# A change to a kernel

A Trainium2 kernel in raw Bass. Each change is traced through the code before it is run; then its result is given, and at the end why.

## The inputs

From the reference program:

~~~python
D_MODEL = 1024
BATCH = 1
SEQ = 1024
DEPTH = 2
GDN_HEADS = 4
GDN_HEAD_DIM = 128
GDN_WIDTH = GDN_HEADS * GDN_HEAD_DIM
GDN_CHUNK = 64
SHORT_CONV = 4
SSD_HEADS = 8
SSD_HEAD_DIM = 64
SSD_WIDTH = SSD_HEADS * SSD_HEAD_DIM
SSD_GROUPS = 2
SSD_STATE = 128
SSD_CHUNK = 64
SSD_XBC = SSD_WIDTH + 2 * SSD_GROUPS * SSD_STATE
HY_SPLITS = (GDN_WIDTH, GDN_WIDTH, GDN_WIDTH, GDN_WIDTH, GDN_HEADS, GDN_HEADS, SSD_WIDTH, SSD_XBC, SSD_HEADS)
HY_IN = sum(HY_SPLITS)
HY_OUT = GDN_WIDTH + SSD_WIDTH
NSA_HEADS = 16
NSA_KV_GROUPS = 2
NSA_HEAD_DIM = 64
NSA_KV = NSA_KV_GROUPS * NSA_HEAD_DIM
CMP_BLOCK = 32
CMP_STRIDE = 16
CMP_HIDDEN = 256
SEL_BLOCK = 64
SEL_TOPK = 6
WINDOW = 512
Q_BLOCK = 64
NSA_SPLITS = (NSA_HEADS * NSA_HEAD_DIM,) + (NSA_KV,) * 6 + (3 * NSA_HEADS,)
NSA_IN = sum(NSA_SPLITS)
NSA_OUT = NSA_HEADS * NSA_HEAD_DIM
D_FF = 256 * ((8 * D_MODEL // 3 + 255) // 256)
FFN_CONV = 3
EPS = 1e-6
SEL_FORCE = 1e9
kernel_name = 'hybrid_gdn_ssd_nsa_convffn'
~~~

The reference program's inputs, by name, type and shape:

~~~text
x: float32 [1, 1024, 1024]
norm_mix: float32 [2, 1024]
norm_ffn: float32 [2, 1024]
norm_final: float32 [1024]
hy_w_in: float32 [1, 1024, 3600]
gdn_conv: float32 [1, 4, 1536]
gdn_a_log: float32 [1, 4]
gdn_dt_bias: float32 [1, 4]
gdn_norm: float32 [1, 128]
ssd_conv: float32 [1, 4, 1024]
ssd_conv_bias: float32 [1, 1024]
ssd_a_log: float32 [1, 8]
ssd_dt_bias: float32 [1, 8]
ssd_d: float32 [1, 8]
ssd_norm: float32 [1, 512]
hy_w_out: float32 [1, 1024, 1024]
nsa_w_in: float32 [1, 1024, 1840]
cmp_pos_k: float32 [1, 32, 64]
cmp_w1_k: float32 [1, 2048, 256]
cmp_w2_k: float32 [1, 256, 64]
cmp_pos_v: float32 [1, 32, 64]
cmp_w1_v: float32 [1, 2048, 256]
cmp_w2_v: float32 [1, 256, 64]
nsa_w_out: float32 [1, 1024, 1024]
ffn_w_up: float32 [2, 1024, 5632]
ffn_conv: float32 [2, 3, 5632]
ffn_conv_bias: float32 [2, 5632]
ffn_w_down: float32 [2, 2816, 1024]
~~~

## The kernel

This version passes the check below. Parts that the changes do not touch are left out, as marked.

~~~python
import concourse.bass as bass
from concourse import mybir
from contextlib import ExitStack
def hybrid_nsa_program(nc, x, norm_mix, norm_ffn, norm_final, hy_w_in, gdn_conv, gdn_a_log, gdn_dt_bias,
                       gdn_norm, ssd_conv, ssd_conv_bias, ssd_a_log, ssd_dt_bias, ssd_d, ssd_norm, hy_w_out,
                       nsa_w_in, cmp_pos_k, cmp_w1_k, cmp_w2_k, cmp_pos_v, cmp_w1_v, cmp_w2_v, nsa_w_out,
                       ffn_w_up, ffn_conv, ffn_conv_bias, ffn_w_down, out):
    f32, f32r, i32 = mybir.dt.float32, mybir.dt.float32r, mybir.dt.int32
    ALU, ACT, AX = mybir.AluOpType, mybir.ActivationFunctionType, mybir.AxisListType
    P = 128
    SEQ, DM = x.shape[1], x.shape[2]
    MT = DM // P
    TT = SEQ // P
    HALF = 512
# ... lines 15 to 18 left out
    FT = DFF // P
    GROUPS = [(0, 8), (8, 7), (15, 7)]
    H16, DH, JH, NG = 16, 64, 8, 2
    NC = (SEQ - 32) // 16 + 1
    NB = SEQ // 64
# ... lines 24 to 26 left out
    C_FBIAS = C_FCONV + 6 * 2 * FT
# ... lines 28 to 34 left out
    with ctx:
        def sb(name, shape, dt=f32):
# ... lines 37 to 39 left out
        with nc.sbuf_tensor("YH", [P, MT, SEQ], f32r) as YH, nc.sbuf_tensor("YL", [P, MT, SEQ], f32r) as YL:
            pass
        Z = sb("Z", [P, 2 * MT, SEQ])
# ... lines 43 to 46 left out
        with nc.sbuf_tensor("SRX", [P, 2, SEQ], f32) as SRX:
            pass
        WL = sb("WL", [P, 2, MT, P], f32r)
        with nc.sbuf_tensor("MH", [P, 8, SEQ], f32r) as MH, nc.sbuf_tensor("ML", [P, 8, SEQ], f32r) as ML:
            pass
        X = sb("X", [P, 19, SEQ])
        XF = X[:, :, :].rearrange("p m n -> p (m n)")
        PTF = sb("PTF", [P, C_POS + 32])
        IDENT, ONES = sb("IDENT", [P, P]), sb("ONES", [P, P])
# ... lines 56 to 61 left out
        SMF = SM[:, :, :].rearrange("p k n -> p (k n)")
        GATE = SMF[:, 384:768].rearrange("p (c n) -> p c n", c=TT)
        BB = SMF[:, 0:2 * TT * NB].rearrange("p (i b) -> p i b", b=NB)
# ... lines 65 to 67 left out
        STAT = sb("STAT", [P, 3, 8])
        QSC = sb("QSC", [P, MT])
        CST = sb("CST", [P, 2, 3, JH])
        ZF = Z[:, :, :].rearrange("p m n -> p (m n)")
        KS2, KW2 = (14, 15), (16, 17)
        W1 = [ZF[:, i * 4096:(i + 1) * 4096].rearrange("p (l n) -> p l n", l=16) for i in range(2)]
        KV2 = [Z[:, 8 + 2 * i:10 + 2 * i, :] for i in range(2)]
        BLK = [ZF[:, (12 + 2 * i) * SEQ:(12 + 2 * i) * SEQ + 16 * NG * NC].rearrange("p (l g n) -> p l g n", l=16, g=NG)
               for i in range(2)]
        H1 = X[:, 9, 0:4 * NG * NC].rearrange("p (f n) -> p f n", f=4)
        KCM = X[:, 18, 0:NG * NC].rearrange("p (g n) -> p g n", g=NG)
        VCM = X[0:NC, 18, 128:256].rearrange("p (g n) -> p g n", g=NG)
        NDC = ZF[:, 0:TT * NC].rearrange("p (c n) -> p c n", c=TT)
        TRI = ZF[:, 2320:2320 + NB * NB].rearrange("p (i j) -> p i j", i=NB)
        NDW, NDB = X[:, 18, 256:896], ZF[:, 2944:2944 + SEQ]
        IMPP = ZF[:, 640:640 + 16 * 65].rearrange("p (i n) -> p i n", i=16)
# ... lines 84 to 94 stand in the diff
        OPENING = JH // 2
        cmp_order = [(2, g * JH, qt) for g in range(NG) for qt in (7,0,6,1,5,2,4,3)]
        waiting, steps = [], [(1, 2 * m, (7,0,6,1,5,2,4,3)[0]) for m in range(OPENING)]
        for i, step in enumerate(cmp_order):
            steps.append(step)
            if i >= 1:
                waiting += [(1, step[1] + 2 * m, step[2]) for m in range(JH // 2)]
            if i == TT - 1:
                group_done = len(steps)
            for j in range(3):
# ... lines 105 to 111 stand in the diff
        SELECTED = len(steps)
        couples = [(g, c, TT - 1 - c) for g in range(NG) for c in range(TT // 2)]
        steps += [(0, g * JH + 2 * m, qt) for g, qa, qb in couples for m in range(JH // 2) for qt in (qb, qa)]
        PER_COUPLE = JH
        cmp_no = [sum(1 for st in steps[:p] if st[0] == 2) for p in range(len(steps) + 1)]
        def keys_of(qt, b):
            return (0, qt + 1) if b == 0 else (max(qt - 4, 0), min(qt, 4) + 1)
# ... lines 119 to 130 stand in the diff
        GWR = SMF[:, 0:MT * 48].rearrange("p (k n) -> p k n", k=MT)
        XI = SMF[:, 9 * 96:9 * 96 + 2 * P].rearrange("p (a n) -> p a n", a=2).bitcast(i32)
        PS = ctx.enter_context(nc.psum_tensor("PS", [P, 8, HALF], f32))
        PSF = PS[:, :, :].rearrange("p b n -> p (b n)")
        def ps_pair(a):
            return PSF[:, (4 + 2 * a) * HALF:(6 + 2 * a) * HALF]
        def X2(ap, k):
            return ap[:, k * SEQ:(k + 1) * SEQ]
        def out_tile(k):
            return 8 + k
        def gemm_ps(slot):
            return PSF[:, slot * 1024:slot * 1024 + 1024]
        xt_scratch = nc.dram_tensor("xt_scratch", [P, MT * SEQ], f32).ap()
# ... lines 144 to 163 left out
             "w_ready xd_ready xe_ready btok_sb y_done yb_ready st_ready hd_ready hs_ready zb_act gn_sq "
             "gn_ss gn_rt gn_done os_hi").split()]
        (f_tap, f_tap2, f_silu, f_mid, f_hi, f_lo, h_chain) = [sem("ffn_" + n) for n in "tap tap2 silu mid hi lo h_chain".split()]
        (n_half, v_t, v_sb, k2_loaded, w1_loaded, w2_loaded, blk_ready, h1_ready, h1_sb, kv_ready, kv_sb, slopes_ready,
         ndc_ready, c_sub, c_mul, imp_c, gate_e, gate_ready, gt_ready, gt_sb,
         bb_ready) = [sem("nsa_" + n) for n in (
# ... lines 170 to 178 stand in the diff
        BETA, GAM, EGT, EL, EGL, DTT, GG = (small(k) for k in range(7))
        T0_, T1_, T2_, T3_ = (small(k) for k in range(7, 11))
        BEG = small(11, GH)
        GP = X[:, 17, 0:TT * 16].rearrange("p (c n) -> p c n", c=TT)
        def chunk(c):
            return slice(c * P, (c + 1) * P)
# ... lines 185 to 192 left out
        for p_ in range(2):
            o_ = 8 * p_
            A_.append(HT[:, o_])
            DT_.append(HT[:, o_ + 1])
            EG_.append(HT[:, o_ + 2])
            BM_.append([HT[:, o_ + 3], HT[:, o_ + 4]])
            M_.append(HT[:, o_ + 5])
            MT_.append(HT[:, o_ + 6])
            KBG_.append(HT[:, o_ + 7])
# ... lines 202 to 211 left out
        HF = H[:, :, :].rearrange("p m n -> p (m n)")
# ... lines 213 to 233 left out
        for row, src in stage_rows:
# ... lines 235 to 242 left out
        def _(sp):
# ... lines 244 to 248 left out
            def load(n, slot, src):
                if not isinstance(n, int) or n >= 2:
                    sp.wait_ge(w_split, n - 1)
                sp.dma_start(WR[:, slot, 0:src.shape[1], :], src).then_inc(w_loaded[slot], 16)
# ... lines 253 to 289 left out
            for dst, src in ((KS2, 10), (KW2, 12)):
                for g, part in enumerate((lower, upper)):
                    for half in (lower, upper):
                        sp.dma_start(X[half, dst[g], :], X[part, src, :]).then_inc(k2_loaded, 16)
            sp.wait_ge(gp_ready, 2)
            for i in range(2):
                for g, part in enumerate((lower, upper)):
                    sp.dma_start(KV2[i][lower, g, :], X[part, 8 + i, :]).then_inc(k2_loaded, 16)
                    sp.dma_start(KV2[i][upper, g, 0:SEQ - 1], X[part, 8 + i, 1:SEQ]).then_inc(k2_loaded, 16)
# ... lines 299 to 312 left out
        def _(pool):
# ... lines 314 to 429 left out
            for m in range(MT):
                for part in range(2):
                    pool.wait_ge(slopes_ready, 2 * m + part + 1)
                    pool.memset(QSC[64 * part:64 * part + 64, m:m + 1], DH ** -0.5 / slopes[2 * m + part]).then_inc(slopes_ready, 1)
# ... lines 434 to 442 left out
            pool.affine_select(out=NDW, in_=NDW, compare_op=ALU.is_gt, fill=-BIG, base=0,
                               pattern=[[1, 640]], channel_multiplier=-1).then_inc(wb_ready, 1)
# ... lines 445 to 456 left out
            pool.affine_select(out=TRI, in_=TRI, compare_op=ALU.is_gt, fill=0.0, base=0,
                               pattern=[[1, NB], [-1, NB]], channel_multiplier=0).then_inc(ndc_ready, 1)
            link(pool.memset(IMPP, 0.0))
            link(pool.iota(NDB, pattern=[[1, SEQ]], base=-(SEQ - P), channel_multiplier=-1, allow_small_or_imprecise_dtypes=True))
            link(pool.affine_select(out=NDB, in_=NDB, compare_op=ALU.is_ge, fill=-BIG, base=SEQ - P,
                                    pattern=[[-1, SEQ]], channel_multiplier=1))
            def slope_step(p):
                b, h, qt = steps[p]
                if b == 2:
                    pool.wait_ge(c_sub, cmp_no[p] + 1)
                    pool.tensor_tensor(scores_of(p), scores_of(p), SLOPE[:, h:h + JH].unsqueeze(2).broadcast_to([P, JH, NC]),
                                       ALU.mult).then_inc(c_mul, 1)
            def scale_step(p):
                b, h, qt = steps[p]
                if b == 2:
                    pool.wait_ge(imp_c, cmp_no[p] + 1)
                    pool.tensor_tensor(scores_of(p), scores_of(p), CST[:, cmp_no[p] % 2, 2, :].unsqueeze(2).broadcast_to([P, JH, NC]),
                                       ALU.mult).then_inc(scaled, 2)
                    return
                w = keys_of(qt, b)[1] * P
                pool.wait_ge(r_ready, p + 1 - cmp_no[p + 1])
# ... lines 478 to 484 stand in the diff
                if c == 0:
                    pool.wait_ge(bb_ready, NG * TT // 2)
                if c >= 2:
                    pool.wait_ge(neg_ready, 2 * (SELECTED + PER_COUPLE * (c - 1)))
                at = 0
                for qt in (qa, qb):
                    w = (qt + 1) * P
                    pool.tensor_tensor(SELB[c % 2][:, at:at + w].rearrange("p (b k) -> p b k", k=64),
                                       NDB[:, SEQ - w:SEQ].rearrange("p (b k) -> p b k", k=64),
# ... lines 494 to 507 stand in the diff
            ffn_splits(1, 3, 4 * MT)
        @block.scalar
        def _(act):
            n_chain = [0]
            def link(ins):
                n_chain[0] += 1
                ins.then_inc(act_chain, 1)
                act.wait_ge(act_chain, n_chain[0])
            def norm(r, n0=None):
# ... lines 517 to 525 left out
                act.activation(RSTD[:, :], PS[:, 4, 0:TT], ACT.Sqrt, scale=1.0 / DM, bias=EPSC[:, 0:1]).then_inc(rt_ready, 1)
            def norm_upper(r):
                for m in range(MT):
                    act.wait_ge(yf_ready, r * MT + m + 1)
                    act.activation(YH[:, m, :], X[:, 17 + m % 2, :], ACT.Copy).then_inc(yh_ready, 1)
            for dst, src in par_pieces:
                act.dma_start(dst, src).then_inc(par_loaded, 16)
            for dst, src, lo in ((ALOG, gdn_a_log, 0), (ALOG, ssd_a_log, GH), (DTB, gdn_dt_bias, 0), (DTB, ssd_dt_bias, GH)):
                n = src.shape[1]
                act.dma_start(dst[:, lo:lo + n], src[0].partition_broadcast(P)).then_inc(vec_loaded, 16)
            for half in range(2):
                act.dma_start(DSK[half * 64:half * 64 + 64, :], ssd_d[0, half::2].partition_broadcast(64), allow_slow_non_contiguous=True).then_inc(vec_loaded, 16)
            for m in range(0, MT, 2):
                act.wait_ge(xt_ready, m + 1)
                act.activation(H[:, m, :], gemm_ps(0), ACT.Copy).then_inc(xt_used, 1)
            norm(0)
            norm_upper(0)
            def conv_tap(n, tile, wcol, bcol):
                act.wait_ge(gemm_done, n + 1)
                bias = 0.0 if bcol is None else PTF[:, bcol:bcol + 1]
                act.activation(X[:, tile, :], gemm_ps(n % 2), ACT.Identity, scale=PTF[:, wcol:wcol + 1], bias=bias).then_inc(tap_ready, 1)
                act.wait_ge(psum_free, n + 1)
                act.activation(X[:, tile, :], X[:, tile, :], ACT.Silu).then_inc(conv_act, 1)
            for n in range(12):
# ... lines 550 to 557 left out
                if 3 <= n <= 10:
# ... lines 559 to 563 left out
                    act.activation(X2(HF, 4 + t % 2), ps_pair(t % 2), ACT.Sqrt, scale=s, bias=EPSC[:, 1:2] if t < 4 else EPSC[:, 0:1]).then_inc(cn_rt, 1)
            act.wait_ge(sm_v, 1)
            link(act.activation(T0_, T0_, ACT.Abs))
            act.activation(T0_, T0_, ACT.Exp, scale=-1.0).then_inc(sm_a, 1)
            act.activation(BETA[:, :, 0:GH], BETA[:, :, 0:GH], ACT.Exp, scale=-1.0).then_inc(sm_a, 1)
            act.wait_ge(vec_loaded, 96)
            act.activation(ALOG[:, :], ALOG[:, :], ACT.Exp).then_inc(sm_a, 1)
# ... lines 571 to 573 left out
            act.activation(EGT, GAM, ACT.Exp).then_inc(sm_a, 1)
            act.activation(EL, T0_, ACT.Exp).then_inc(sm_a, 1)
            act.activation(EGL, T1_, ACT.Exp).then_inc(sm_a, 1)
            def prep(c):
                p = c % 2
                act.wait_ge(dif_ready, 2 * c + 1)
                act.activation(A_[p], A_[p], ACT.Exp, scale=-1.0).then_inc(dec_ready, 1)
                act.wait_ge(dif_ready, 2 * c + 2)
                act.activation(DT_[p], DT_[p], ACT.Exp).then_inc(dec_ready, 1)
                if c >= 2:
                    act.wait_ge(u_ready, c - 1)
                act.activation(EG_[p], PS[:, 4 + 3 * p, :], ACT.Exp).then_inc(eg_ready, 1)
            prep(0)
            prep(1)
            for pair in range(TT // 2):
                for p in range(2):
                    act.wait_ge(mt0_ready, 2 * pair + p + 1)
                    act.activation(MT_[p], PS[:, 2 * p, :], ACT.Copy).then_inc(mt_ready, 1)
                for l in range(1, 7):
                    for p in range(2):
# ... lines 594 to 598 left out
                        act.activation(T1B[p], PS[:, 2 * p, :], ACT.Copy).then_inc(t1_sb, 1)
                for p in range(2):
# ... lines 601 to 603 left out
                    act.activation(NWK_[p], PS[:, 2 * p, :], ACT.Copy, scale=-1.0).then_inc(nwk_ready, 1)
                for p in range(2):
                    c = 2 * pair + p
                    act.wait_ge(o_ready, c + 1)
                    act.activation(X[:, 8:12, chunk(c)], heads4(PS[:, 1 + 2 * p, :]), ACT.Copy).then_inc(o_sb, 1)
                    if c + 2 < TT:
                        prep(c + 2)
            for h in range(GH):
# ... lines 612 to 621 left out
                act.activation(X[:, 16, :], gemm_ps(n % 2), ACT.Silu).then_inc(za_act, 1)
                act.wait_ge(on_ss, h + 1)
                act.activation(X[:, 17, :], ps_pair(h % 2), ACT.Sqrt, scale=1.0 / P, bias=EPSC[:, 0:1]).then_inc(on_rt, 1)
            for t in range(8):
                conv_tap(U_XBC + t, t, C_SCONV + 3 * 8 + t, C_SBIAS + t)
            for c in range(TT):
                act.wait_ge(sdt_raw, c + 1)
                act.activation(W8_[c % 2], W8_[c % 2], ACT.Exp).then_inc(sdt_exp, 1)
                if c >= 2:
                    act.wait_ge(y_done, c - 1)
                act.activation(EG8_[c % 2], PSF[:, 0:1024], ACT.Exp).then_inc(seg_ready, 1)
                act.wait_ge(btok_ready, c + 1)
                act.activation(BT_[c % 2][:, 0:256], PS[:, 6, 0:256], ACT.Copy).then_inc(btok_sb, 1)
            for m in range(4):
# ... lines 636 to 639 left out
                act.activation(X[:, 16 + m % 2, :], gemm_ps(n % 2), ACT.Silu).then_inc(zb_act, 1)
# ... lines 641 to 644 left out
                if m % 2 == 1:
                    g = m // 2
                    act.wait_ge(gn_ss, m + 1)
                    act.activation(X[:, 2 + g, :], ps_pair(g), ACT.Sqrt, scale=1.0 / 256, bias=EPSC[:, 0:1]).then_inc(gn_rt, 1)
            for k in range(MT):
                if k >= 4:
                    act.wait_ge(gn_done, k - 3)
                act.activation(YH[:, k, :], X[:, out_tile(k), :], ACT.Copy).then_inc(os_hi, 1)
            def ffn(l, norm_no):
# ... lines 654 to 656 left out
                for first, count in GROUPS:
                    with act.Fori(0, count) as j:
                        act.wait_ge(f_lo, j + (pairs + 1))
                        for s in range(2):
                            act.wait_ge(gemm_done, j * 2 + (n0 + s + 1))
                            tap = C_FCONV + l * 6 * FT + 2 * 2 * FT + s * FT + first
                            act.activation(X[:, 16 + s, :], gemm_ps(s), ACT.Identity, scale=PTF[:, bass.ds(j + tap, 1)],
                                           bias=PTF[:, bass.ds(j + (C_FBIAS + l * 2 * FT + s * FT + first), 1)]).then_inc(f_tap, 1)
# ... lines 665 to 667 left out
                        act.activation(MHF[:, bass.ds(j * SEQ, SEQ)], X[:, 16, :], ACT.Copy).then_inc(f_hi, 1)
# ... lines 669 to 674 left out
            for u in range(14):
                n = U_NSA + u
                act.wait_ge(gemm_done, n + 1)
                act.activation(X[:, u, 0:HALF], gemm_ps(n % 2)[:, 0:HALF], ACT.Copy, scale=QSC[:, u:u + 1] if u < MT else 1.0).then_inc(n_half, 1)
            act.wait_ge(gt_ready, 2)
            act.activation(Z[0:48, 0, :], PSF[0:48, 6 * HALF:8 * HALF], ACT.Copy).then_inc(gt_sb, 1)
            for i, t in enumerate((VS, VW)):
                act.wait_ge(v_t, i + 1)
                act.activation(X[:, t, :], gemm_ps(i), ACT.Copy).then_inc(v_sb, 1)
            act.wait_ge(gp_ready, 2)
            act.activation(GATE, PS[:, 4, 0:TT * 48].rearrange("p (c n) -> p c n", c=TT), ACT.Exp, scale=-1.0).then_inc(gate_e, 1)
            for i in range(4):
                act.wait_ge(h1_ready, i + 1)
                act.wait_ge(k2_loaded, 16 * 16)
                act.activation(H1[:, i, :], PS[:, i, 0:NG * NC], ACT.Silu).then_inc(h1_sb, 1)
            def exp_step(p):
                b, h, qt = steps[p]
                if b == 2:
                    act.wait_ge(c_mul, cmp_no[p] + 1)
# ... lines 694 to 716 stand in the diff
                act.activation(YH[:, m, :], OACC[:, m, :], ACT.Copy).then_inc(ot_hi, 1)
            ffn(1, 3)
            norm(4, U_FFN[1] + 60)
            act.wait_ge(rstd_ready, 5)
            for tt in range(TT):
                act.wait_ge(ft_ready, tt + 1)
                act.activation(X[:, tt, 0:HALF], gemm_ps(tt % 2)[:, 0:HALF], ACT.Copy, scale=RSTD[:, tt:tt + 1]).then_inc(fout_sb, 1)
        @block.vector
        def _(dve):
# ... lines 726 to 744 left out
            def norm_apply(r, wcol, y0):
                norm_factor(r)
                for m in range(MT):
                    if m >= 2:
                        dve.wait_ge(y_ready, y0 + m - 1)
                    dve.scalar_tensor_tensor(out=X[:, 17 + m % 2, :], in0=H[:, m, :], scalar=PTF[:, wcol + m:wcol + m + 1],
                                             in1=PSF[:, 4 * HALF:6 * HALF], op0=ALU.mult, op1=ALU.mult).then_inc(yf_ready, 1)
# ... lines 752 to 756 left out
            dve.tensor_copy(PTF[:, 0:C_GNORM + 1], PSF[:, 4 * HALF:4 * HALF + C_GNORM + 1]).then_inc(pt_ready, 1)
            dve.tensor_copy(PTF[:, C_POS:C_POS + 32], PSF[:, 4 * HALF + C_POS:4 * HALF + C_POS + 32]).then_inc(pt_ready, 1)
            for m in range(1, MT, 2):
                dve.wait_ge(xt_ready, m + 1)
                dve.tensor_copy(H[:, m, :], gemm_ps(1)).then_inc(xt_used_odd, 1)
# ... lines 762 to 796 left out
            dve.tensor_copy(X2(HF, 7)[0:16], PSF[0:16, 6 * HALF:8 * HALF]).then_inc(gt_sb, 1)
# ... lines 798 to 945 left out
            def residual(n0, r, last):
                for m in range(MT):
                    n = n0 + m
                    dve.wait_ge(gemm_done, n + 1)
                    dve.tensor_tensor(H[:, m, :], H[:, m, :], gemm_ps(n % 2), ALU.add).then_inc(psum_free, 1)
# ... lines 951 to 960 left out
            def ffn(l, norm_no, y0, last):
# ... lines 962 to 965 left out
                for first, count in GROUPS:
# ... lines 967 to 984 left out
                    if first + count < FT:
                        with dve.Fori(0, MT // 2) as m:
                            for s in range(2):
                                dve.wait_ge(gemm_done, m * 2 + (n0 + s + 1))
                                part = HF[:, bass.ds(m * 2 * SEQ + s * SEQ, SEQ)]
                                dve.tensor_tensor(part, part, gemm_ps(s), ALU.add).then_inc(psum_free, 1)
# ... lines 991 to 995 left out
            for u in range(14):
# ... lines 997 to 999 left out
                dve.tensor_scalar(X[:, u, HALF:], gemm_ps(n % 2)[:, HALF:], QSC[:, u:u + 1] if u < MT else 1.0, None,
                                  ALU.mult).then_inc(psum_free, 1)
            dve.wait_ge(gate_e, 1)
            link(dve.tensor_scalar(GATE, GATE, 1.0, None, ALU.add))
            dve.reciprocal(GATE, GATE).then_inc(gate_ready, 1)
            dve.wait_ge(k2_loaded, 16 * 16)
            for i in range(2):
                for g in range(NG):
                    src = bass.AP(KV2[i].tensor, KV2[i].offset + g * SEQ, [list(KV2[i].ap[0]), [2, 16], [16, NC]])
                    dve.tensor_tensor(BLK[i][:, :, g, :], src, PTF[:, C_POS + 16 * i:C_POS + 16 * i + 16].unsqueeze(2).broadcast_to([P, 16, NC]),
                                      ALU.add).then_inc(blk_ready, 1)
            dve.wait_ge(kv_ready, 1)
            dve.tensor_copy(KCM, PS[:, 4, 0:NG * NC].rearrange("p (g n) -> p g n", g=NG)).then_inc(kv_sb, 1)
            dve.tensor_copy(VCM, PS[0:NC, 5, 0:P].rearrange("p (g n) -> p g n", g=NG)).then_inc(kv_sb, 1)
            dve.wait_ge(ndc_ready, 3)
            link(dve.tensor_scalar(MUL, VI, -1.0, None, ALU.is_lt))
            link(dve.tensor_scalar(ADD, VI, -1.0, 1e9, ALU.is_ge, ALU.mult))
            link(dve.tensor_scalar(VI, VI, 0.0, -2e9, ALU.is_gt, ALU.mult))
            link(dve.tensor_tensor(ADD, ADD, VI, ALU.add))
            link(dve.memset(MUL[:, :, 0:1], 0.0))
            link(dve.memset(ADD[:, :, 0:1], 1e9))
            def cmp_front(p):
# ... lines 1022 to 1029 stand in the diff
                link(dve.tensor_reduce(out=top, in_=cs, op=ALU.max, axis=AX.X))
                link(dve.tensor_scalar(top, top, -1e20, None, ALU.max))
                dve.tensor_tensor(cs, cs, top.unsqueeze(2).broadcast_to([P, JH, NC]), ALU.subtract).then_inc(c_sub, 1)
            def cmp_back(p):
                b, h, qt = steps[p]
                cs, rs, scale = scores_of(p), CST[:, cmp_no[p] % 2, 1, :], CST[:, cmp_no[p] % 2, 2, :]
                dve.wait_ge(p_ready, 2 * p + 2)
                link(dve.tensor_reduce(out=rs, in_=cs, op=ALU.add, axis=AX.X))
                link(dve.tensor_scalar(rs, rs, 1e-30, None, ALU.max))
                link(dve.reciprocal(rs, rs))
                link(dve.tensor_tensor(scale.rearrange("p (e m) -> p e m", e=2), rs.rearrange("p (e m) -> p e m", e=2),
                                       GATE[:, qt, h:h + JH].rearrange("p (m e) -> p e m", e=2), ALU.mult))
                link(dve.tensor_tensor(CPN, cs, rs.unsqueeze(2).broadcast_to([P, JH, NC]), ALU.mult))
                dve.tensor_reduce(out=IMPP[:, (h // JH) * TT + qt, 1:1 + NC], in_=CPN.rearrange("p h n -> p n h"), op=ALU.add,
# ... lines 1044 to 1050 stand in the diff
                src = PS[:, 6 + p % 2, :].rearrange("p (m q) -> p m q", m=4)
                if p == OPENING:
                    dve.tensor_tensor(dst, dst, src, ALU.add).then_inc(o_used, 1)
                else:
                    dve.tensor_copy(dst, src).then_inc(o_used, 1)
            dve.wait_ge(gate_ready, 1)
            def cols(g, t):
                return IMPP[:, g * TT:(g + 1) * TT, t:t + 4 * NB - 3:4]
# ... lines 1059 to 1067 left out
            def select(k, done):
                dve.wait_ge(imp_c, done)
                v = IMP[:, 2 * k:2 * k + 2, :]
                vi, vj = v.unsqueeze(3).broadcast_to([P, 2, NB, NB]), v.unsqueeze(2).broadcast_to([P, 2, NB, NB])
                link(dve.tensor_tensor(RGT, vj, vi, ALU.is_gt))
                link(dve.tensor_tensor(REQ, vj, vi, ALU.is_equal))
                link(dve.tensor_tensor(REQ, REQ, TRI.unsqueeze(1).broadcast_to([P, 2, NB, NB]), ALU.mult))
                link(dve.tensor_tensor(RGT, RGT, REQ, ALU.add))
                link(dve.tensor_reduce(out=v, in_=RGT, op=ALU.add, axis=AX.X))
                dve.tensor_scalar(BB[:, 2 * k:2 * k + 2, :], v, 5.5, -BIG, ALU.is_ge, ALU.mult).then_inc(bb_ready, 1)
            def bias_step(p):
                b, h, qt = steps[p]
                if b == 2:
                    cmp_front(p)
                    return
                w = keys_of(qt, b)[1] * P
                if b == 0:
                    dve.wait_ge(selb_ready, 2 * ((p - SELECTED) // PER_COUPLE) + 2)
                    bias = selected_bias(p)
# ... lines 1087 to 1097 stand in the diff
                b, h, qt = steps[p]
                if b == 2:
                    cmp_back(p)
                    return
                at = (2 * p) % 8
                dve.wait_ge(p_ready, 2 * p + 2)
                dve.reciprocal(STAT[:, 2, at:at + 2], STAT[:, 1, at:at + 2]).then_inc(r_ready, 1)
            def out_step(p):
                b, h, qt = steps[p]
# ... lines 1107 to 1113 stand in the diff
                if p < OPENING:
# ... lines 1115 to 1138 stand in the diff
            residual(U_NOUT, 3, True)
            ffn(1, 3, 4 * MT, True)
            dve.wait_ge(rt_ready, 5)
            dve.reciprocal(RSTD[:, :], RSTD[:, :]).then_inc(rstd_ready, 1)
            dve.wait_ge(rstd_ready, 5)
            for tt in range(TT):
                dve.wait_ge(ft_ready, tt + 1)
                dve.tensor_scalar(X[:, tt, HALF:], gemm_ps(tt % 2)[:, HALF:], RSTD[:, tt:tt + 1], None, ALU.mult).then_inc(fout_upper, 1)
        @block.tensor
        def _(pe):
            def unit(n, slot, k, hi, lo, first_of=None, last_of=None):
# ... lines 1150 to 1152 left out
                for i in range(k):
# ... lines 1154 to 1157 left out
                    for w, y in ((WH, hi), (WH, lo), (WL, hi)):
                        for a in range(2):
                            ins = pe.matmul(PS[:, 2 * slot + a, :], w[:, slot, i, :], y[:, i, a * HALF:(a + 1) * HALF],
                                            start=(i == 0 and w is WH and y is hi), stop=(i == k - 1 and w is WL))
# ... lines 1162 to 1424 left out
            for g in range(NG):
                for f in range(2):
                    ins = pe.matmul(PS[0:NC, 5, g * DH:(g + 1) * DH], H1[:, 2 + f, g * NC:(g + 1) * NC], W2V[:, f, :],
                                    start=(f == 0), stop=(f == 1))
            ins.then_inc(kv_ready, 1)
            def head_part(h):
                return slice(64 * (h % 2), 64 * (h % 2) + 64)
            def scores(p):
                b, h, qt = steps[p]
                if p >= 1:
                    pe.wait_ge(neg_ready, 2 * p)
                if b == 2:
                    for j in range(JH):
                        part = head_part(j)
                        ins = pe.matmul(PS[:, 2 * (j % 2), (j // 2) * NC:(j // 2 + 1) * NC], X[part, (h + j) // 2, chunk(qt)],
                                        KCM[part, h // JH, :], start=True, stop=True)
                    ins.then_inc(sc_ready, 2)
                    return
                first, tiles = keys_of(qt, b)
                kt = (KS2, KW2)[b][h // JH]
                for a in range(0, tiles * P, HALF):
                    e = min(tiles * P, a + HALF)
                    for i in range(2):
                        part = head_part(h + i)
                        ins = pe.matmul(gemm_ps(i)[:, a:e], X[part, h // 2, chunk(qt)], X[part, kt, first * P + a:first * P + e],
# ... lines 1450 to 1504 stand in the diff
            norm_sum(4)
            pe.wait_ge(fin_ready, MT)
            pe.wait_ge(psum_free, 194)
            for tt in range(TT):
                if tt >= 2:
                    pe.wait_ge(fout_sb, tt - 1)
                    pe.wait_ge(fout_upper, tt - 1)
                for m in range(MT):
                    ins = pe.transpose(gemm_ps(tt % 2)[:, chunk(m)], H[:, m, chunk(tt)], IDENT[:, :])
# ... lines 1514 to 1519 left out
def kernel(**inputs):
# ... lines 1521 to 1526 left out
    for name in _INS:
        a = _np.ascontiguousarray(inputs[name])
        arrays[f"in_{name}_dram"] = a
        args.append(nc.dram_tensor(f"in_{name}_dram", a.shape, _mybir.dt.from_np(a.dtype), kind="ExternalInput").ap())
    for i, (shape, dtype) in enumerate(_OUTS):
        dt = _mybir.dt.from_np(_np.dtype(dtype))
        args.append(nc.dram_tensor(f"out_{i}_dram", shape, dt, kind="ExternalOutput").ap())
# ... lines 1534 to 1536 left out
~~~

## The check

Each version is built for the chip and then run in the instruction-level simulator with its race detector on. The run must end, and the outputs must be finite and agree with the reference within bounds. A version can fail by a data race, a semaphore race, a deadlock, NaN or inf, wrong values, a read of memory that it has not written, or a refusal by the build. The simulator fills memory that was never written with NaN and refuses most reads of bytes that still belong to an earlier tile. The race detector takes semaphore waits and drains, with what follows from them, as order. Queue order serves between TensorE's matmuls and transposes, except in the row-tile case below; on another engine it does not order a compute instruction's write after an earlier compute instruction's read, whatever the distance. It also counts as data races, when nothing orders them, two engines on one PSUM bank and 32-partition quadrant, reads included; two matmuls from different row tiles of one tiling mode into one bank and quadrant; and two Pool instructions in which different Q7 cores both read or both write the same 16 partitions, the cores being counted from each operand's start partition. A wait on an engine's compute instruction covers its earlier compute instructions. Most reads of SBUF or PSUM bytes last written under another tensor's name are refused, padding included.

## Change 1, to the kernel above

~~~diff
--- before.py
+++ after.py
@@ -84,11 +84,10 @@
         VI, MUL, ADD = [ZF[:, 1680 + i * 128:1808 + i * 128].rearrange("p (c b) -> p c b", c=TT) for i in range(3)]
         IMP = ZF[:, 2064:2320].rearrange("p (i b) -> p i b", b=NB)
         SELB = [ZF[:, 640 + i * 9 * P:640 + (i + 1) * 9 * P] for i in range(2)]
-        PTR = [ZF[:, (4 + 2 * i) * SEQ:(6 + 2 * i) * SEQ] for i in range(2)]
-        RGT, REQ = [PTR[i][:, 1280:1280 + 512].rearrange("p (c i j) -> p c i j", c=2, i=NB) for i in range(2)]
-        CPN = PTR[0][:, 1280:1280 + JH * NC].rearrange("p (h n) -> p h n", h=JH)
-        SR = [X[:, 8, :], X[:, 9, :], X[:, 10, :], X[:, 12, :]]
-        SR += [SRX[:, i, :] for i in range(2)]
+        PTR = [ZF[:, 4 * SEQ + i * HALF:4 * SEQ + (i + 1) * HALF] for i in range(5)]
+        RGT, REQ = [ZF[:, 6656 + i * 512:7168 + i * 512].rearrange("p (c i j) -> p c i j", c=2, i=NB) for i in range(2)]
+        CPN = ZF[:, 7680:7680 + JH * NC].rearrange("p (h n) -> p h n", h=JH)
+        SR = [XF[:, 8 * SEQ:11 * SEQ], XF[:, 12 * SEQ:13 * SEQ], SRX[:, :, :].rearrange("p i n -> p (i n)")]
         OACC = Z[:, 8:16, :]
         VS, VW = 11, 13
         slopes = [2.0 ** (-8.0 * (h + 1) / H16) for h in range(H16)]
@@ -105,7 +104,7 @@
                 if waiting:
                     waiting.sort(key=lambda st: st[2])
                     steps.append(waiting.pop(-1 if j != 2 else 0))
-        first_select = [group_done + 3, len(steps) + 2]
+        first_select = [group_done + 3, len(steps) - 1]
         waiting.sort(key=lambda st: st[2])
         while waiting:
             steps.append(waiting.pop(-1 if len(steps) % 2 else 0))
@@ -119,12 +118,37 @@
         pair_groups = [0]
         for b_, h_, qt_ in steps:
             pair_groups.append(pair_groups[-1] + (2 if b_ == 2 else (2 * keys_of(qt_, b_)[1] + 3) // 4))
+        LAG, AHEAD = 3, 3
+        score_at, scores_free = [], []
+        ring, at_ = 0, 0
+        placed = []
+        for p_, (b_, h_, qt_) in enumerate(steps):
+            width = JH * 64 if b_ == 2 else keys_of(qt_, b_)[1] * P
+            mine_, behind = [], -1
+            for i_ in range(1 if b_ == 2 else 2):
+                if at_ + width > SR[ring].shape[1]:
+                    ring, at_ = (ring + 1) % len(SR), 0
+                behind = max([behind] + [q for r, lo, hi, q in placed if r == ring and lo < at_ + width and at_ < hi])
+                placed = [e for e in placed if e[0] != ring or e[2] <= at_ or e[1] >= at_ + width]
+                placed.append((ring, at_, at_ + width, p_))
+                mine_.append((ring, at_))
+                at_ += width
+            assert behind < max(p_ - AHEAD, 0)
+            score_at.append(mine_)
+            scores_free.append(behind + 1)
+        def score_buf(p, i, a, e):
+            r, lo = score_at[p][i]
+            return SR[r][:, lo + a:lo + e]
+        group_step = [p_ for p_ in range(len(steps)) for _ in range(pair_groups[p_], pair_groups[p_ + 1])]
+        def by_vector(g):
+            return group_step[g] >= SELECTED and g % 4 == 3
+        n_vector = [sum(by_vector(k) for k in range(g)) for g in range(len(group_step) + 1)]
         def selected_bias(p):
             b, h, qt = steps[p]
             at = 0 if qt < TT // 2 else TT - 1 - qt + 1
             return SELB[((p - SELECTED) // PER_COUPLE) % 2][:, at * P:(at + qt + 1) * P]
         def scores_of(p):
-            return SR[(2 * p) % 6][:, 0:JH * NC].rearrange("p (h n) -> p h n", h=JH)
+            return score_buf(p, 0, 0, JH * NC).rearrange("p (h n) -> p h n", h=JH)
         MHF, MLF = [t[:, :, :].rearrange("p m n -> p (m n)") for t in (MH, ML)]
         LV = X[:, 18, 0:7 * P].rearrange("p (l n) -> p l n", l=7)
         LT = X[:, 18, 7 * P:8 * P]
@@ -170,9 +194,9 @@
              "half v_t v_sb k2_loaded w1_loaded w2_loaded blk_ready h1_ready h1_sb kv_ready kv_sb slopes_ready "
              "ndc_ready c_sub c_mul imp_c gate_e gate_ready gt_ready gt_sb "
              "bb_ready").split()]
-        (y_ready2, wb_ready, selb_ready, sc_ready, neg_ready, p_ready, r_ready, scaled, tr_done, pt_sb, pv_done, o_used,
+        (y_ready2, wb_ready, selb_ready, sc_ready, neg_ready, p_ready, r_ready, scaled, tr_done, pt_sb, pt_sv, pv_done, o_used,
          ot_hi, fin_ready, ft_ready, fout_sb, fout_upper, out_stored) = [sem("att_" + n) for n in (
-             "y_ready2 wb_ready selb_ready sc_ready neg_ready p_ready r_ready scaled tr_done pt_sb pv_done o_used "
+             "y_ready2 wb_ready selb_ready sc_ready neg_ready p_ready r_ready scaled tr_done pt_sb pt_sv pv_done o_used "
              "ot_hi fin_ready ft_ready fout_sb fout_upper out_stored").split()]
         def small(k, heads=NH):
             return SM[:, k, 0:TT * heads].rearrange("p (c h) -> p c h", c=TT)
@@ -478,7 +502,7 @@
                 for i in range(2):
                     n = 2 * p + i
                     gate = (1 + b) * H16 + h + i
-                    pool.tensor_scalar(SR[n % 6][:, 0:w], SR[n % 6][:, 0:w], STAT[:, 2, n % 8:n % 8 + 1], GATE[:, qt, gate:gate + 1],
+                    pool.tensor_scalar(score_buf(p, i, 0, w), score_buf(p, i, 0, w), STAT[:, 2, n % 8:n % 8 + 1], GATE[:, qt, gate:gate + 1],
                                        ALU.mult, ALU.mult).then_inc(scaled, 1)
             def couple_bias(c):
                 g, qa, qb = couples[c]
@@ -494,14 +518,18 @@
                                        BB[:, g * TT + qt, 0:w // 64].unsqueeze(2).broadcast_to([P, w // 64, 64]),
                                        ALU.add).then_inc(selb_ready, 1)
                     at += w
-            slope_step(0)
+            for p in range(AHEAD):
+                slope_step(p)
+            for p in range(AHEAD - 1):
+                scale_step(p)
             for p in range(len(steps)):
-                if p + 1 < len(steps):
-                    slope_step(p + 1)
-                c, before = divmod(p + 3 - SELECTED, PER_COUPLE)
-                if before == 0 and 0 <= c < len(couples):
+                if p + AHEAD < len(steps):
+                    slope_step(p + AHEAD)
+                c, within = divmod(p + AHEAD + 1 - SELECTED, PER_COUPLE)
+                if within == 0 and 0 <= c < len(couples):
                     couple_bias(c)
-                scale_step(p)
+                if p + AHEAD - 1 < len(steps):
+                    scale_step(p + AHEAD - 1)
             pool.wait_ge(tr_done, pair_groups[len(steps)])
             splits(U_NOUT, 2)
             splits(U_NOUT + 2, MT - 2)
@@ -694,23 +722,27 @@
                     act.activation(scores_of(p), scores_of(p), ACT.Exp).then_inc(p_ready, 2)
                     return
                 w = keys_of(qt, b)[1] * P
-                for n in (2 * p, 2 * p + 1):
+                for i in range(2):
+                    n = 2 * p + i
                     act.wait_ge(neg_ready, n + 1)
-                    act.activation(SR[n % 6][:, 0:w], SR[n % 6][:, 0:w], ACT.Exp, scale=-1.0, bias=STAT[:, 0, n % 8:n % 8 + 1],
+                    act.activation(score_buf(p, i, 0, w), score_buf(p, i, 0, w), ACT.Exp, scale=-1.0, bias=STAT[:, 0, n % 8:n % 8 + 1],
                                    accum_out=STAT[:, 1, n % 8:n % 8 + 1]).then_inc(p_ready, 1)
             def evacuate(p):
                 b, h, qt = steps[p]
                 tiles, rows = (JH, NC) if b == 2 else (2 * keys_of(qt, b)[1], P)
-                if p >= 2:
-                    act.wait_ge(pv_done, p - 1)
                 for i, g in enumerate(range(pair_groups[p], pair_groups[p + 1])):
+                    if by_vector(g):
+                        continue
                     w = min(4, tiles - 4 * i) * P
                     act.wait_ge(tr_done, g + 1)
-                    act.activation(PTR[p % 2][0:rows, i * 512:i * 512 + w], PS[0:rows, 4 + g % 2, 0:w], ACT.Copy).then_inc(pt_sb, 1)
-            exp_step(0)
+                    if g >= len(PTR):
+                        act.wait_ge(pv_done, g - len(PTR) + 1)
+                    act.activation(PTR[g % len(PTR)][0:rows, 0:w], PS[0:rows, 4 + g % 2, 0:w], ACT.Copy).then_inc(pt_sb, 1)
+            for p in range(AHEAD - 1):
+                exp_step(p)
             for p in range(len(steps)):
-                if p + 1 < len(steps):
-                    exp_step(p + 1)
+                if p + AHEAD - 1 < len(steps):
+                    exp_step(p + AHEAD - 1)
                 evacuate(p)
             act.wait_ge(o_used, len(steps))
             for m in range(MT):
@@ -1022,8 +1054,8 @@
                 b, h, qt = steps[p]
                 cs, top = scores_of(p), CST[:, cmp_no[p] % 2, 0, :]
                 dve.wait_ge(sc_ready, 2 * p + 2)
-                if p >= 3:
-                    dve.wait_ge(tr_done, pair_groups[p - 2])
+                if scores_free[p]:
+                    dve.wait_ge(tr_done, pair_groups[scores_free[p]])
                 dve.tensor_tensor(cs.rearrange("p (e h) n -> p e h n", e=2), PS[:, 0:4:2, 0:4 * NC].rearrange("p e (h n) -> p e h n", h=4),
                                   NDC[:, qt, :].unsqueeze(1).unsqueeze(1).broadcast_to([P, 2, 4, NC]), ALU.add).then_inc(neg_ready, 2)
                 dve.wait_ge(neg_ready, 2 * p + 2)
@@ -1044,7 +1076,7 @@
                                   axis=AX.X).then_inc(imp_c, 1)
             def cmp_out(p):
                 b, h, qt = steps[p]
-                dve.wait_ge(pv_done, p + 1)
+                dve.wait_ge(pv_done, pair_groups[p + 1])
                 if p >= 1:
                     dve.wait_ge(o_used, p)
                 dst = OACC[:, h // 2:h // 2 + 4, chunk(qt)]
@@ -1087,11 +1119,12 @@
                 else:
                     dve.wait_ge(wb_ready, 1)
                     bias = NDW[:, 640 - w:640]
-                for n in (2 * p, 2 * p + 1):
+                if scores_free[p]:
+                    dve.wait_ge(tr_done, pair_groups[scores_free[p]])
+                for i in range(2):
+                    n = 2 * p + i
                     dve.wait_ge(sc_ready, n + 1)
-                    if p >= 3:
-                        dve.wait_ge(tr_done, pair_groups[p - 2])
-                    dve.tensor_tensor_reduce(out=SR[n % 6][:, 0:w], in0=gemm_ps(n % 2)[:, 0:w], in1=bias, scale=-slopes[h + n % 2],
+                    dve.tensor_tensor_reduce(out=score_buf(p, i, 0, w), in0=gemm_ps(n % 2)[:, 0:w], in1=bias, scale=-slopes[h + n % 2],
                                              scalar=3e38, op0=ALU.add, op1=ALU.min,
                                              accum_out=STAT[:, 0, n % 8:n % 8 + 1]).then_inc(neg_ready, 1)
             def norm_step(p):
@@ -1107,7 +1140,7 @@
                 if b == 2:
                     cmp_out(p)
                     return
-                dve.wait_ge(pv_done, p + 1)
+                dve.wait_ge(pv_done, pair_groups[p + 1])
                 if p >= 1:
                     dve.wait_ge(o_used, p)
                 o, src = OACC[:, h // 2, chunk(qt)], PS[:, 6 + p % 2, 0:P]
@@ -1115,24 +1148,38 @@
                     dve.tensor_copy(o, src).then_inc(o_used, 1)
                 else:
                     dve.tensor_tensor(o, o, src, ALU.add).then_inc(o_used, 1)
-            bias_step(0)
-            bias_step(1)
-            norm_step(0)
+            def ends(g):
+                return g >= 0 and (g + 1) in pair_groups
+            def evacuate(p):
+                tiles = 2 * keys_of(steps[p][2], steps[p][0])[1]
+                for i, g in enumerate(range(pair_groups[p], pair_groups[p + 1])):
+                    if by_vector(g):
+                        w = min(4, tiles - 4 * i) * P
+                        dve.wait_ge(tr_done, g + 1)
+                        dve.wait_ge(pv_done, g - len(PTR) + 1)
+                        dve.tensor_copy(PTR[g % len(PTR)][:, 0:w], PS[:, 4 + g % 2, 0:w]).then_inc(pt_sv, 1)
+                    if ends(g - LAG):
+                        out_step(group_step[g - LAG])
+            for p in range(AHEAD):
+                bias_step(p)
+            for p in range(AHEAD - 1):
+                norm_step(p)
             for p in range(len(steps)):
-                if p + 2 < len(steps):
-                    bias_step(p + 2)
-                if p + 1 < len(steps):
-                    norm_step(p + 1)
-                if p >= 2:
-                    out_step(p - 2)
+                if p + AHEAD < len(steps):
+                    bias_step(p + AHEAD)
+                if p + AHEAD - 1 < len(steps):
+                    norm_step(p + AHEAD - 1)
                 for g in range(NG):
                     k, between = divmod(p - first_select[g], 3)
                     if k == 0 and between == 0:
                         importance(g)
                     if 0 <= k < TT // 2 and between == 1:
-                        select(g * TT // 2 + k, cmp_no[min(p + 2, len(steps))])
-            out_step(len(steps) - 2)
-            out_step(len(steps) - 1)
+                        select(g * TT // 2 + k, cmp_no[min(p + AHEAD, len(steps))])
+                evacuate(p) if steps[p][0] != 2 else [out_step(group_step[g - LAG]) for g in range(pair_groups[p], pair_groups[p + 1])
+                                                      if ends(g - LAG)]
+            for g in range(pair_groups[-1] - LAG, pair_groups[-1]):
+                if ends(g):
+                    out_step(group_step[g])
             for m in range(MT):
                 dve.wait_ge(ot_hi, m + 1)
                 dve.tensor_tensor(YL[:, m, :], OACC[:, m, :], YH[:, m, :].bitcast(f32), ALU.subtract).then_inc(y_ready2, 1)
@@ -1450,55 +1497,57 @@
                                         start=True, stop=True)
                         if e == tiles * P:
                             ins.then_inc(sc_ready, 1)
-            def turn(p):
+            def evacuated(g):
+                if by_vector(g):
+                    pe.wait_ge(pt_sv, n_vector[g + 1])
+                else:
+                    pe.wait_ge(pt_sb, g + 1 - n_vector[g + 1])
+            def turn(g):
+                p = group_step[g]
                 b, h, qt = steps[p]
                 tiles = JH // 2 if b == 2 else keys_of(qt, b)[1]
                 rows = NC if b == 2 else P
-                for i, g in enumerate(range(pair_groups[p], pair_groups[p + 1])):
-                    if g >= 2:
-                        pe.wait_ge(pt_sb, g - 1)
-                    for k in range(4 * i, min(4 * i + 4, 2 * tiles)):
-                        if k < 2:
-                            pe.wait_ge(scaled, 2 * p + (2 if b == 2 else k + 1))
-                        src = scores_of(p)[:, (k % 2) * 4 + k // 2, :] if b == 2 else SR[(2 * p + k % 2) % 6][:, (k // 2) * P:(k // 2 + 1) * P]
-                        ins = pe.transpose(PS[0:rows, 4 + g % 2, (k - 4 * i) * P:(k - 4 * i + 1) * P], src, IDENT[:, :])
-                    ins.then_inc(tr_done, 1)
-                    groups = pair_groups[p + 1] - pair_groups[p]
-                    if p >= 1 and groups <= 2:
-                        if i == groups - 1:
-                            values(p - 1, 0, 1)
-                    elif p >= 1:
-                        values(p - 1, i, groups)
-            def values(p, part, parts):
+                i = g - pair_groups[p]
+                if g >= 2:
+                    evacuated(g - 2)
+                for k in range(4 * i, min(4 * i + 4, 2 * tiles)):
+                    if k < 2:
+                        pe.wait_ge(scaled, 2 * p + (2 if b == 2 else k + 1))
+                    src = scores_of(p)[:, (k % 2) * 4 + k // 2, :] if b == 2 else score_buf(p, k % 2, (k // 2) * P, (k // 2 + 1) * P)
+                    ins = pe.transpose(PS[0:rows, 4 + g % 2, (k - 4 * i) * P:(k - 4 * i + 1) * P], src, IDENT[:, :])
+                ins.then_inc(tr_done, 1)
+            def values(g):
+                p = group_step[g]
                 b, h, qt = steps[p]
-                g = h // JH
-                if part == 0:
-                    pe.wait_ge(pt_sb, pair_groups[p + 1])
-                    if p >= 2:
-                        pe.wait_ge(o_used, p - 1)
-                n = JH if b == 2 else keys_of(qt, b)[1]
-                mine = range(n * part // parts, n * (part + 1) // parts)
+                i = g - pair_groups[p]
+                evacuated(g)
+                if i == 0 and p >= 2:
+                    pe.wait_ge(o_used, p - 1)
+                pt = PTR[g % len(PTR)]
                 if b == 2:
-                    for j in mine:
-                        ins = pe.matmul(PS[head_part(j), 6 + p % 2, (j // 2) * P:(j // 2 + 1) * P], VCM[:, g, :],
-                                        PTR[p % 2][0:NC, j * P:(j + 1) * P], start=True, stop=True)
+                    for j in range(4 * i, 4 * i + 4):
+                        ins = pe.matmul(PS[head_part(j), 6 + p % 2, (j // 2) * P:(j // 2 + 1) * P], VCM[:, h // JH, :],
+                                        pt[0:NC, (j - 4 * i) * P:(j - 4 * i + 1) * P], start=True, stop=True)
                 else:
                     first, tiles = keys_of(qt, b)
-                    for t in mine:
-                        for i in range(2):
-                            ins = pe.matmul(PS[head_part(i), 6 + p % 2, 0:P],
-                                            X[:, (VS, VW)[b], (first + t) * P + g * DH:(first + t) * P + g * DH + DH],
-                                            PTR[p % 2][:, (2 * t + i) * P:(2 * t + i + 1) * P], start=(t == 0), stop=(t == tiles - 1))
-                if part == parts - 1:
-                    ins.then_inc(pv_done, 1)
+                    for k in range(4 * i, min(4 * i + 4, 2 * tiles)):
+                        t = k // 2
+                        ins = pe.matmul(PS[head_part(k), 6 + p % 2, 0:P],
+                                        X[:, (VS, VW)[b], (first + t) * P + (h // JH) * DH:(first + t) * P + (h // JH) * DH + DH],
+                                        pt[:, (k - 4 * i) * P:(k - 4 * i + 1) * P], start=(t == 0), stop=(t == tiles - 1))
+                ins.then_inc(pv_done, 1)
             pe.wait_ge(kv_sb, 2)
-            scores(0)
-            scores(1)
+            for p in range(AHEAD):
+                scores(p)
             for p in range(len(steps)):
-                if p + 2 < len(steps):
-                    scores(p + 2)
-                turn(p)
-            values(len(steps) - 1, 0, 1)
+                if p + AHEAD < len(steps):
+                    scores(p + AHEAD)
+                for g in range(pair_groups[p], pair_groups[p + 1]):
+                    turn(g)
+                    if g >= LAG:
+                        values(g - LAG)
+            for g in range(pair_groups[-1] - LAG, pair_groups[-1]):
+                values(g)
             pe.wait_ge(y_ready2, MT)
             units(U_NOUT, MT)
             ffn(1, 3, 4 * MT)
~~~

### Trace

1. The hunks in order.
- Buffers: PTR becomes five 512-column slots at ZF 4096..6656. RGT/REQ move to 6656..7680, CPN to 7680..8184. SR becomes three rings of 3072, 1024 and 2048 columns.
- `first_select[1]` becomes `len(steps) - 1`.
- A build-time allocator gives score_at/scores_free; group_step, by_vector and n_vector are new.
- Semaphore pt_sv is new.
- Pool, Activation, Vector and TensorE run deeper (AHEAD 3). Values and pv_done go by group with LAG 3. Vector evacuates groups with g % 4 == 3 from SELECTED on.

2. Step list. OPENING gives steps 0-3 (qt 7). cmp steps fall at 4, 5, 9, 13, ..., 61. The mixed loop ends at length 65, with 15 left waiting (one qt 1, six qt 2, eight qt 3), so SELECTED = 80 and the total is 144. first_select = [33, 64].

3. Spaces. CPN ends at 7680 + 8*63 = 8184, below OACC at 8192. NDB ends at 3968, below PTR. The new places held W1[1]; Vector waits `kv_ready`, and Activation waits tr_done, both later on TensorE than the W1 reads. XF 8..11 and 12 avoid VS = 11, VW = 13 and KS2/KW2 at 14-17; their old contents were DMA sources, for which Vector waits k2_loaded 256, and in tile 9 H1, whose matmuls come before the `kv_ready` that Vector waits for. SRX is written before each read, and Pool's later splits wait for the last tr_done. Closed.

4. Does `assert behind < max(p_ - AHEAD, 0)` stop the build? It needs behind ≤ p-4.
- Steps 0-3 are eight pieces of 640: ring 0 takes four, ring 1 one, ring 2 three. Step 4 (512) wraps to ring 0 over step 0: 0 < 1.
- Through step 64, four neighbouring steps after the opening include a cmp step, so at most seven pieces of ≤ 640. From any start the rings hold seven (in ring 0, tail and front hold ≥ 3, plus 1 and 3).
- By hand, step 64 ends at ring 0, 1792, and step 79 at ring 1, 512.
- Step 80 (2x1024) fills ring 2 over 74/75. Step 82 takes ring 0 256..2304, behind 78 = 82-4. Step 84 takes ring 1 and ring 2 0..1024, behind 80. Step 86 goes over 81/82, behind 82.
- Couple 1: 88 over 84, 90 over 86. Couple 2: 96 at ring 0 2304..3072 and ring 1, behind 92; 98 behind 94. Couple 3: 104 behind 100, 108 behind 104.
- Group 1: 112 behind 108, 114 behind 110, 116 behind 112, 118 behind 114, 122 behind 118, 124 behind 120, 126 behind 122. Step 128 starts at ring 0 2304 with the layout of step 96, so the rest repeats.
The assertion holds, often with equality.

5. Does dropping partly overlapped entries from `placed` hide a reader? The step that removes an entry has waited, on Vector, for tr_done of the removed step. Later Vector writes follow that wait. Closed.

6. STAT has slots for four steps. Can bias_step(q) or its followers overwrite a live slot?
- STAT 0: bias_step(q) follows norm_step(q-2), which waited p_ready, so exp of q-4 has read it.
- STAT 1: exp_step(q) waits neg_ready from bias_step(q), issued after the reciprocal of q-4; that wait covers earlier Vector instructions.
- STAT 2: Pool reads it in scale_step(q-4), and norm_step(q) has no direct Pool wait. Its p_ready comes from exp_step(q), which Activation issues after `evacuate(q-3)`; that waited tr_done, which follows scaled of q-3. Groups that Activation skips are waited for by Vector itself in evacuate(q-3). Ordered.

7. CST has two cmp slots. Adjacent cmp steps 4 and 5 use different slots; step 9 reuses slot 0. norm_step(9) is ordered after scale_step(6) by the chain of step 6. CPN's rewrite by the next cmp_back comes after a linked reduction, which covers the earlier read.

8. Transposes and PTR. turn(g) waits evacuated(g-2) before reusing bank 4 + g%2. The counters split exactly: pt_sv waits n_vector[g+1], pt_sb waits g+1-n_vector[g+1]. Slot g%5 is overwritten after `pv_done, g - len(PTR) + 1`, hence after values(g-5). Trips g = 0 and 4 need no wait; g = 5 waits 1. Vector and Activation read opposite banks, or the same bank with evacuated() and tr_done between them. The Trainium skill's PSUM page says two engines on one bank and quadrant collide, reads included; those waits keep them apart.

9. Values. Group i covers k = 4i..4i+3, t = k//2, head k%2; start at t == 0 in distinct column halves, stop at the last t. cmp handles j = 4i..4i+3 from its own slot at j-4i. Bank 6 + p%2 is reused after `o_used, p - 1`, so out_step(p-2) is done. out_step waits `pair_groups[p + 1]`, the full group count. The PSUM page's rule that first_mm clears bits by bank and quadrant does no harm: the two halves occupy different quadrants, and cmp outputs do not accumulate.

10. Is there a cycle of waits? scores(p+3) needs neg_ready of p+2, from Vector iteration p-1. bias_step(p+3) waits tr_done of steps ≤ p-1 at the latest, which TensorE issues in iteration p-1. norm_step(p+2) needs exp_step(p+2), after Activation's evacuate(p-1); TensorE's turns of p-1 need scaled of p-1, from Pool iteration p-3. Inside a four-group step, turn of the third waits for evacuation of the first, done by Activation or by Vector iteration p, after scores(p+3) has been issued. Vector's out_step at group g waits values(g-3), issued after turn(g), which needs evacuation only to g-2. values of a step's first group occurs at least two groups after the group at which out_step(p-2) falls due. No cycle.

11. Selection. select on group 1 runs at 65, 68, 71, 74, waiting imp_c = cmp_no[p+3], exactly the norm steps issued. Group 0's first, at 34, waits 9, and norm_step(36) has run. importance(1) at 64 follows norm_step(61), at iteration 59; the body's lines are left out, but norm_step(66)'s p_ready traces to bias_step(66), issued after it. Pool's couple_bias(0) at p = 76 waits bb_ready 8, reached at Vector iteration 74; bias_step(80) needs it at iteration 77. couple_bias(2) at p = 92 waits neg_ready 176, iteration 84. SELB over IMP and TRI is written only after all selects. Closed.

12. The ending: Vector's tail covers the last three groups through `ends(g)`, TensorE's tail issues the last three values, and o_used reaches 144 for Activation. The copy from PSUM to SBUF in fp32 is legal on Vector.

13. No fault was met. The riskiest new accesses are the STAT 2 overwrite, closed by `act.wait_ge(tr_done, g + 1)` ahead of exp_step, and the tight ring placement, closed by the hand count. The forecast is a pass, with some doubt for left-out lines.

Verdict before the run: it passes the check (chance of passing: 86 in 100).

### Result

The version passed the check. It also gave the right result on a Trainium2 chip.

## Why change 1 passed

A near version deadlocked:

~~~text
DeadlockException: Deadlock detected!
simulate(): machine quiescent with 29 timeline(s) still parked — deadlock:
  core 0 I-16092: parked on SemWait { wait: SyncWait { sync_type: semaphore, id: 238, ant_name: Some("att_neg_ready"), wait_mode: sem_ge_imm, wait_value: Some(162), wait_reg: None }, receive_overhead_ns: 29 }
  core 0 I-1664: parked on SemWait { wait: SyncWait { sync_type: semaphore, id: 233, ant_name: Some("nsa_bb_ready"), wait_mode: sem_ge_imm, wait_value: Some(8), wait_reg: None }, receive_overhead_ns: 35 }
[cut]
~~~

From that version to this one:

~~~diff
--- before.py
+++ after.py
@@ -105,5 +105,5 @@
                     waiting.sort(key=lambda st: st[2])
                     steps.append(waiting.pop(-1 if j != 2 else 0))
-        first_select = [group_done + 3, len(steps) + 2]
+        first_select = [group_done + 3, len(steps) - 1]
         waiting.sort(key=lambda st: st[2])
         while waiting:
~~~

The place most easily broken is the eighth `select`, which must be issued before Vector blocks in `bias_step(80)`. The mixed loop leaves `len(steps)` at 65, so `first_select = [group_done + 3, len(steps) - 1]` gives 64, and group 1's selects run in Vector iterations 65, 68, 71 and 74. With AHEAD = 3, `bias_step(80)` is issued in iteration 77 and waits on selb_ready. Pool's `couple_bias(0)` supplies that only after `pool.wait_ge(bb_ready, NG * TT // 2)`, that is 8.

The near version has `len(steps) + 2`, 67, so the selects fall at 68, 71, 74 and 77. In iteration 77 `bias_step(80)` precedes the select. Vector waits for Pool, and Pool waits for a select queued behind that wait.

Vector's own wait on selb_ready is not among the printed lines. They show Pool's end, nsa_bb_ready parked at 8, and att_neg_ready at 162. The latter fits `pe.wait_ge(neg_ready, 2 * p)` in `scores(81)`, since step 80 never raises neg_ready; the instruction's engine is not printed, so this match is likely.

Before change 1, 67 was safe: `bias_step(p + 2)` reached step 80 only in iteration 78. The deciding rule is in-order issue with blocking waits, read from the code and confirmed by the message.

The trace in hindsight. Step 11 decided it: selects at 65, 68, 71, 74, bb_ready 8 reached at iteration 74, `bias_step(80)` at 77. It did not state how tight this is: three iterations later, at 77, the last select falls behind the wait.

Recounted: 4 + 16 + 45 = 65 steps, 15 waiting, SELECTED 80; the allocator's "ring 0, 1792" after step 64 and "ring 1, 512" after step 79 both come out by hand. The build's acceptance settles the assertion of step 4.

Step 11 rested on left-out lines for the body of `importance`. The pass settles that doubt for the simulator, and the right result on the chip is a separate run.

To carry over. When a change issues a step's front part further ahead, recount in which iteration each engine reaches its first blocking wait, and check that every producer on that same queue, here the last `select`, is issued ahead of that wait.
